# A change to a kernel

A Trainium2 kernel in raw Bass. Each change is traced through the code before it is run; then its result is given, and at the end why.

## The inputs

From the reference program:

~~~python
D_MODEL = 1024
BATCH = 1
SEQ = 256
DEPTH = 2
DEC_BATCH = 8
DEC_SEQ = 1
PAST_LEN = 1024
PAGE_SIZE = 128
N_A_LAYERS = DEPTH // 2
N_B_LAYERS = DEPTH - N_A_LAYERS
CHUNK = 128
D_A = D_MODEL
A_GROUPS = 8
A_GROUP_DIM = D_A // A_GROUPS
N_HEADS = 8
HEAD_DIM = D_MODEL // (2 * N_HEADS)
V_DIM = 2 * HEAD_DIM
ROT_DIM = HEAD_DIM // 4
ROPE_THETA = 500000.0
Q_BLOCK = 128
N_EXPERTS = 16
N_EXPERT_GROUPS = 4
EXPERTS_PER_GROUP = N_EXPERTS // N_EXPERT_GROUPS
TOP_K = 2
D_EXPERT = 512
DEEPNORM_ALPHA = (2 * DEPTH) ** 0.25
DEEPNORM_BETA = (8 * DEPTH) ** -0.25
LN_EPS = 1e-5
kernel_name = 'yoco_gmlp_diffattn_moe_step'
~~~

The reference program's inputs, by name, type and shape:

~~~text
x_prompt: float32 [1, 256, 1024]
x_sample: float32 [8, 1, 1024]
cache_k: float32 [80, 128, 8, 2, 64]
cache_v: float32 [80, 128, 8, 128]
page_table: int32 [8, 8]
c_prompt: float32 [1, 1024]
c_sample: float32 [8, 1024]
ada_w: float32 [2, 1024, 6144]
ada_b: float32 [2, 6144]
ln_g: float32 [2, 2, 1024]
ln_b: float32 [2, 2, 1024]
a_w_in: float32 [1, 1024, 2048]
a_ln_g: float32 [1, 1024]
a_ln_b: float32 [1, 1024]
a_w_s: float32 [1, 8, 128, 128]
a_b_s: float32 [1, 8, 128]
a_w_out: float32 [1, 1024, 1024]
kv_w_k: float32 [1024, 1024]
kv_w_v: float32 [1024, 1024]
b_w_q: float32 [1, 1024, 1024]
b_lam_q1: float32 [1, 64]
b_lam_k1: float32 [1, 64]
b_lam_q2: float32 [1, 64]
b_lam_k2: float32 [1, 64]
b_subln_g: float32 [1, 128]
b_w_o: float32 [1, 1024, 1024]
router_w: float32 [1024, 16]
router_bias: float32 [16]
moe_w_gate: float32 [2, 16, 1024, 512]
moe_w_up: float32 [2, 16, 1024, 512]
moe_w_down: float32 [2, 16, 512, 1024]
~~~

## The kernel

This version passes the check below. Parts that the changes do not touch are left out, as marked.

~~~python
import math
from contextlib import ExitStack, contextmanager
import numpy as np
import concourse.bass as bass
from concourse import mybir
F32 = mybir.dt.float32
I32 = mybir.dt.int32
ALU = mybir.AluOpType
ACT = mybir.ActivationFunctionType
AX = mybir.AxisListType
P = 128
D = 1024
C = D // P
TP = 256
NB = 8
T = TP + NB
DEPTH = 2
NE = 16
EG = 4
FE = 512
FB = FE // P
H = 8
HD = 64
# ... lines 24 to 27 left out
ROT = HD // 4
ALPHA = (2 * DEPTH) ** 0.25
EPS = 1e-5
LAM_INIT = 0.8 - 0.6 * math.exp(-0.3 * 1)
NEG = -1e30
# ... lines 33 to 41 stand in the diff
    k[:, K_ID:K_ID + P] = np.eye(P)
    half = ROT // 2
    for c in range(2):
        for i in range(half):
            a, b = c * HD + i, c * HD + half + i
# ... lines 47 to 64 stand in the diff
        self.sem, self.n, self.turn = sem, 0, None
    def add(self, k=1):
        self.n += k
        return self.value()
    def value(self, back=0):
        v = self.n - back
        return v if self.turn is None else self.turn + v
@contextmanager
def turns(eng, count, per):
    before = {t: t.n for t in per}
# ... lines 75 to 80 left out
        t.turn = None
        t.n = before[t] + k * count
def build(nc, a, o):
    with ExitStack() as ctx:
        def sb(name, shape, dt=F32):
            return ctx.enter_context(nc.sbuf_tensor(name, shape, dt))
        def sem(name):
            return ctx.enter_context(nc.semaphore(name))
        wring = sb("wring", [P, SLOTS, TILE])
        kst = sb("kst", [P, K_N])
# ... lines 91 to 99 stand in the diff
        wsT = sb("wsT", [P, 8, P])
        bsb = sb("bsb", [P, 8, P])
        ws00 = sb("ws00", [P, 8])
        rw = sb("rw", [P, C, NE])
# ... lines 104 to 112 stand in the diff
        lgT = sb("lgT", [NE, T])
        lg = sb("lg", [P, 3, NE])
        score = sb("score", [P, 3, NE])
        sel = sb("sel", [P, 3, NE])
        top = [sb(f"top{i}", [P, 3, NE]) for i in range(2)]
# ... lines 118 to 133 stand in the diff
        mrow = mrows[0:NR, :].rearrange("p (b n) -> p b n", b=2)
        psc = mrows[:, :].rearrange("p (j c s) -> p j c s", j=2, c=2)
# ... lines 136 to 139 left out
        smx = lamx[:, 2:4, :].rearrange("p a d -> p (a d)")
        wnew = lamx[:, 2, :].rearrange("p (b h) -> p b h", b=NB)
# ... lines 142 to 149 stand in the diff
        sS, sE = tokB[:, 0, :], tokB[:, 1, :]
        ksm = ws[:, :, :].rearrange("p g n -> p (g n)")
        osb = bsb[:, :, :].rearrange("p g n -> p (g n)")
        qtok = wsT[:, :, :].rearrange("p g n -> p (g n)")
        pj = [ctx.enter_context(nc.psum_tensor(f"pj{i}", [P, 512], F32)) for i in range(NBANK)]
        tb = [ctx.enter_context(nc.psum_tensor(f"tb{i}", [P, 512], F32)) for i in range(2)]
        st = [ctx.enter_context(nc.psum_tensor(f"st{i}", [P, T], F32)) for i in range(2)]
# ... lines 157 to 159 left out
        stored = {n: sem(f"{n}_stored") for n in ("cv", "kp", "ks", "vp", "vs", "yp", "ys")}
        pool_own = sem("pool_own")
        ws_masked = sem("ws_masked")
        c_silu = sem("c_silu")
        pj_done, pj_evac = sem("pj_done"), sem("pj_evac")
        tb_done, tb_evac = sem("tb_done"), sem("tb_evac")
        st_done = sem("st_done")
        dve_own = sem("dve_own")
        op_ready = sem("op_ready")
        act_in = sem("act_in")
# ... lines 170 to 176 stand in the diff
        @block.tensor
        def _(pe):
            g, b, sd = Tally(pj_done), Tally(tb_done), Tally(st_done)
            op, an, sqn = Tally(op_ready), Tally(a_ready), Tally(sq_ready)
            loads = [0] * SLOTS
            banks = [0]
            def loaded(s, k=1, turn=0):
                loads[s] += 16 * k
                pe.wait_ge(slot_in[s], turn + loads[s])
            def operand():
                pe.wait_ge(op_ready, op.add())
            def squares():
                pe.wait_ge(sq_ready, sqn.add())
            def group(rows, n, pairs):
# ... lines 191 to 199 left out
            def small(parts):
                if b.n >= 2:
                    pe.wait_ge(tb_evac, b.value(1))
                bank = tb[b.n % 2]
                for (rows, c0, n), fn in parts:
                    m = fn(bank[0:rows, c0:c0 + n])
                m.then_inc(tb_done, 1)
                b.add()
            def emptied():
                pe.wait_ge(tb_evac, b.value())
            def tr(src, rows=P):
                return lambda dst: pe.transpose(dst, src, ident[0:rows, 0:rows])
            def mm(lhsT, rhs, start=True, stop=True):
                return lambda dst: pe.matmul(dst, lhsT, rhs, start=start, stop=stop)
            def project(s, src, turn=0):
                loaded(s, turn=turn)
                w = wring[:, s, :].rearrange("p (k n) -> p k n", n=512)
                for f in range(4):
# ... lines 218 to 224 stand in the diff
            def norm(src):
                stat(src, 0)
                squares()
                stat(sqT, 1)
            def to_tokens(src):
                for q in range(2):
                    small([((NB, c * P, P), tr(src[:, 4 * q + c, TP:T])) for c in range(4)])
                for j in range(2):
                    for q in range(2):
                        small([((P, c * P, P), tr(src[:, 4 * q + c, j * P:(j + 1) * P])) for c in range(4)])
# ... lines 235 to 281 left out
            def moe(l):
                operand()
# ... lines 284 to 316 stand in the diff
            operand()
            for s in (0, 1, 3, 4):
# ... lines 319 to 407 left out
        def _(sp):
# ... lines 409 to 412 left out
            def load(s, src, groups, n=512):
                if free[s]:
                    sp.wait_ge(*free[s])
                sp.dma_start(slot(s, n), src).then_inc(slot_in[s], 16)
                done[0] += groups
                free[s] = (pj_done, done[0])
# ... lines 419 to 428 left out
            sp.dma_start(vrow[V_SUB:V_SUB + 1, :], a["b_subln_g"]).then_inc(rows_in, 16)
            sp.dma_start(arow, a["ada_b"].rearrange("l (c p) -> (l c) p", p=P)).then_inc(rows_in, 16)
            sp.dma_start(tokB[:], a["x_prompt"][0].rearrange("(j p) d -> p j d", p=P)).then_inc(x_in, 16)
            sp.dma_start(tokA[0:NB, 2, :], a["x_sample"].rearrange("b t d -> (b t) d")).then_inc(x_in, 16)
            for n in range(12):
                load(n % SLOTS, columns("ada_w", n, 0), 1)
            for n in range(4):
# ... lines 436 to 471 stand in the diff
            for s, n in ((3, 0), (4, 1)):
                load(s, columns("kv_w_v", n), 4)
# ... lines 474 to 503 left out
            for n in range(2):
                sp.wait_ge(pj_done, spread + 3 * (7 + n))
                sp.dma_start(slot(4 + n), columns("b_w_o", n, 0)).then_inc(slot_in[4 + n], 16)
            values = at["values"]
# ... lines 508 to 510 left out
                        pages(vals, t * 2 + (2 + seq), k, 2 * seq + k, pj_done, t * 4 + (values + 2 * (seq + 1)))
            free[0] = free[1] = (pj_done, values + 14)
# ... lines 513 to 519 stand in the diff
            sp.dma_start(o["y_sample"].rearrange("b t d -> (b t) d"), tokA[0:NB, 2, :]).then_inc(stored["ys"], 16)
            for n in stored:
                sp.wait_ge(stored[n], 16)
        @block.gpsimd
        def _(pool):
            pool.dma_start(ptab[:], a["page_table"].rearrange("(o b) n -> o (b n)", o=1)).then_inc(table_in, 16)
            pool.dma_start(ws[:], a["a_w_s"][0].rearrange("g i j -> i g j")).then_inc(small_in, 16)
            pool.dma_start(bsb[:], a["a_b_s"].to_broadcast([P, 8, P])).then_inc(small_in, 16)
# ... lines 528 to 530 left out
            pool.dma_start(rbias[:], a["router_bias"].rearrange("(o e) -> o e", o=1).to_broadcast([P, NE])).then_inc(small_in, 16)
# ... lines 532 to 560 stand in the diff
            sd = Tally(st_done)
            def square(src):
                act.wait_ge(act_in, inp.add())
                act.activation(sqT[:], src, ACT.Square).then_inc(sq_ready, 1)
# ... lines 565 to 571 stand in the diff
                evac(mrow[:, n % 2, :], rows=NR, n=512)
            act.wait_ge(rows_in, 16 * 8)
            act.activation(crow, crow, ACT.Silu).then_inc(c_silu, 1)
# ... lines 575 to 578 left out
            act.wait_ge(pool_own, 1)
            norm(zT)
            for f in range(C):
                evac(yT[:, f, :])
# ... lines 583 to 615 stand in the diff
                evac(abT[:, f, :])
# ... lines 617 to 621 left out
            for s in range(NB):
# ... lines 623 to 632 stand in the diff
                    act.wait_ge(act_in, inp.add())
                    act.activation(pex[:, j, 0, 0:n], psc[:, j, 0, 0:n], ACT.Exp, bias=pst[:, j, 0:1],
                                   accum_out=pst[:, j, 2:3]).then_inc(act_out, 1)
                    act.activation(pex[:, j, 1, 0:n], psc[:, j, 1, 0:n], ACT.Exp, bias=pst[:, j, 1:2],
                                   accum_out=pst[:, j, 3:4]).then_inc(act_out, 1)
                if h:
                    act.wait_ge(tb_done, at[f"rows{h - 1}"])
# ... lines 640 to 643 left out
            act.activation(yT[:], yT[:], ACT.Sqrt).then_inc(act_out, 1)
# ... lines 645 to 649 left out
            assert g.n == at["end"]
# ... lines 651 to 657 stand in the diff
                dve.wait_ge(dve_own, own.add())
            def last_empty():
                dve.wait_ge(tb_evac, tbe.value())
            def batch():
                dve.wait_ge(tb_done, tbe.value() + 1)
                return tb[tbe.n % 2]
            def empty(ins):
                ins.then_inc(tb_evac, 1)
                tbe.add()
            def ready(ins):
                ins.then_inc(op_ready, 1)
                dve.wait_ge(op_ready, op.add())
            def ask(ins):
                ins.then_inc(act_in, 1)
                inp.add()
            def answered(n=1):
                dve.wait_ge(act_out, out.add(n))
            def mod_rows(l, n):
                bank = batch()[:, 0:64].rearrange("p (c r) -> p c r", r=16)[:, :, 0:NR]
                plus = 1.0 if (n // 2) % 3 else 0.0
                bias = adabT[:, 48 * l + 4 * n:48 * l + 4 * n + 4].unsqueeze(2).to_broadcast([P, 4, NR])
# ... lines 679 to 685 left out
            def residual(gate, groups):
                link(dve.tensor_scalar(xT[:], xT[:], ALPHA, None, ALU.mult))
                if groups:
                    dve.wait_ge(pj_evac, groups)
                for c in range(C):
                    dve.scalar_tensor_tensor(yT[:, c, 0:TP], yT[:, c, 0:TP], mT[:, gate + c, 0:1], xT[:, c, 0:TP],
                                             ALU.mult, ALU.add)
                link(dve.tensor_tensor(yT[:, :, TP:T], yT[:, :, TP:T], mT[:, gate:gate + C, 1:NR], ALU.mult))
                ready(dve.tensor_tensor(yT[:, :, TP:T], yT[:, :, TP:T], xT[:, :, TP:T], ALU.add))
            def across(x):
# ... lines 696 to 702 stand in the diff
                link(dve.tensor_tensor(src, src, across(rs[:]), ALU.mult))
# ... lines 704 to 707 left out
            def tokens(sample, prompt):
                for q in range(2):
                    empty(dve.tensor_copy(sample[0:NB, q * 512:(q + 1) * 512], batch()[0:NB, :]))
# ... lines 711 to 716 stand in the diff
            empty(dve.tensor_copy(adabT[:], bank[:, P:P + 96]))
# ... lines 718 to 744 left out
            def reduce(dst, src, op):
                link(dve.tensor_reduce(dst, src, AX.X, op))
            def first_max(dst, src, keys, shape):
                reduce(one[:], src, ALU.max)
                link(dve.tensor_tensor(dst, src, one[:].to_broadcast(shape), ALU.is_equal))
                link(dve.tensor_tensor(dst, dst, keys, ALU.mult))
# ... lines 751 to 756 stand in the diff
                bank = batch()[:, 0:3 * NE].rearrange("p (j e) -> p j e", e=NE)
# ... lines 758 to 760 left out
                full = [P, 3, NE]
# ... lines 762 to 781 left out
                keys = kidx[:].unsqueeze(1).to_broadcast(full)
# ... lines 783 to 832 stand in the diff
                last_empty()
# ... lines 834 to 838 left out
            for q in range(2):
# ... lines 840 to 846 stand in the diff
            ask(dve.tensor_reduce(lams[0:1, 0:2].unsqueeze(2), lv[:, :, 0, :], AX.X, ALU.add))
# ... lines 848 to 875 left out
            m3 = smx.rearrange("p (b x) -> p b x", b=NB)
# ... lines 877 to 903 stand in the diff
                    bank = batch()
# ... lines 905 to 945 left out
def kernel(**inputs):
    import concourse.bacc as bacc
    from concourse.bass_utils import run_bass_kernel_spmd
# ... lines 949 to 954 stand in the diff
    build(nc, ins, outs)
    r = run_bass_kernel_spmd(nc, [arrays], core_ids=[0])
    return tuple(r.results[0][f"out_{n}"] for n, _ in _OUTS)
~~~

## The check

Each version is built for the chip and then run in the instruction-level simulator with its race detector on. The run must end, and the outputs must be finite and agree with the reference within bounds. A version can fail by a data race, a semaphore race, a deadlock, NaN or inf, wrong values, a read of memory that it has not written, or a refusal by the build. The simulator fills memory that was never written with NaN and refuses most reads of bytes that still belong to an earlier tile.

## Change 1, to the kernel above

~~~diff
--- before.py
+++ after.py
@@ -33,9 +33,15 @@
 SLOTS = 6
 TILE = 4096
 NBANK = 4
+TOP = 2
+SLOT_N = TOP * T
+SPAN = P
+PACK = SLOT_N + SPAN
+NK = -(-SLOT_N // P)
+LAST = SLOT_N - (NK - 1) * P
 NR = 1 + NB
-K_ID, K_ROT, K_ONE, K_MEAN, K_MASK, K_COS, K_SIN = 0, 128, 256, 384, 512, 768, 768 + T
-K_N = 768 + 2 * T
+K_ID, K_ROT, K_ONE, K_TRI, K_MASK, K_IOTA, K_PART = 0, 128, 256, 384, 512, 768, 768 + T
+K_N = 768 + T + 5
 V_LNG, V_LNB, V_AG, V_AB, V_SUB, V_N = 0, 32, 64, 72, 80, 81
 def constants():
     k = np.zeros((P, K_N), np.float32)
@@ -47,18 +53,24 @@
             k[b, K_ROT + a] = -1.0
             k[a, K_ROT + b] = 1.0
     k[:, K_ONE:K_ONE + P] = 1.0
-    k[:, K_MEAN:K_MEAN + P] = 1.0 / D
+    k[:, K_TRI:K_TRI + P] = np.arange(P)[:, None] < np.arange(P)[None, :]
+    k[:, K_IOTA:K_IOTA + T] = np.arange(T)
     k[:, K_MASK + P:K_MASK + 2 * P] = np.where(
         np.arange(P)[:, None] >= np.arange(P)[None, :], 0.0, NEG)
+    k[:, K_PART:K_PART + 5] = np.arange(P)[:, None] + P * np.arange(5)[None, :]
+    return k
+def rotary():
+    k = np.zeros((P, 2, T), np.float32)
+    half = ROT // 2
     inv = 1.0 / (np.float32(500000.0) ** (np.arange(0, ROT, 2, dtype=np.float32) / ROT))
     pos = np.concatenate([np.arange(TP), np.full(NB, PAST)]).astype(np.float32)
     ang = (pos[None, :] * inv.astype(np.float32)[:, None]).astype(np.float32)
-    k[:, K_COS:K_COS + T] = 1.0
+    k[:, 0] = 1.0
     for c in range(2):
         for r in range(2):
             a = c * HD + r * half
-            k[a:a + half, K_COS:K_COS + T] = np.cos(ang)
-            k[a:a + half, K_SIN:K_SIN + T] = np.sin(ang)
+            k[a:a + half, 0] = np.cos(ang)
+            k[a:a + half, 1] = np.sin(ang)
     return k
 class Tally:
     def __init__(self, sem):
@@ -91,9 +103,8 @@
         xT = sb("xT", [P, C, T])
         hT = sb("hT", [P, C, T])
         yT = sb("yT", [P, C, T])
-        sqT = sb("sqT", [P, C, T])
-        abT = sb("abT", [P, 2 * C, T])
-        cqT = sb("cqT", [P, C, T])
+        reg1 = sb("reg1", [P, C * PACK])
+        reg2 = sb("reg2", [P, C * PACK])
         tokA = sb("tokA", [P, 3, D])
         tokB = sb("tokB", [P, 2, D])
         ws = sb("ws", [P, 8, P])
@@ -104,9 +115,7 @@
         rbias = sb("rbias", [P, NE])
         vT = sb("vecT", [P, V_N])
         adabT = sb("adabT", [P, 96])
-        crows = sb("crows", [P, D])
         cT = sb("cT", [P, C, NR])
-        mrows = sb("mrows", [P, D])
         mT = sb("mT", [P, 48, NR])
         rs = sb("rs", [P, T])
         epsc = sb("epsc", [P, 1])
@@ -118,16 +127,40 @@
         key = sb("key", [P, 3, NE])
         pair = [sb(f"pair{i}", [P, 3, EG]) for i in range(4)]
         one = sb("one", [P, 3, 1])
+        stack = sb("stack", [P, 3, 4, NE])
+        sg = sb("sg", [P, 3, 6])
+        ncol = sb("ncol", [NE, 1])
+        pos = sb("pos", [P, 3, NE])
+        nrow = sb("nrow", [P, 2 * NE])
+        lim = sb("lim", [P, 2, NE])
+        starts = sb("starts", [1, 3 * NE + 1], I32)
+        startf = sb("startf", [1, 3 * NE + 1])
         kidx = sb("kidx", [P, NE])
-        kint = sb("kint", [P, NE], I32)
         ptab = sb("ptab", [1, NB * NPG], I32)
         lamx = sb("lamx", [P, 4, HD])
         lams = sb("lams", [1, 5])
         nlam = sb("nlam", [P, 1])
         subg = sb("subg", [P, 1])
         pst = sb("pst", [P, 2, 6])
-        snew = sb("snew", [P, NB, 16])
         scol = sb("scol", [P, 1])
+        abT = reg1[:, 0:2 * C * T].rearrange("p (c t) -> p c t", t=T)
+        crows = reg1[:, 2 * C * T:C * PACK]
+        cqT = reg2[:, 0:C * T].rearrange("p (c t) -> p c t", t=T)
+        sqT = reg2[:, C * T:2 * C * T].rearrange("p (c t) -> p c t", t=T)
+        mrows = reg2[:, 2 * C * T:C * PACK]
+        xg = reg1[:, :].rearrange("p (c n) -> p c n", n=PACK)
+        yg = reg2[:, :].rearrange("p (c n) -> p c n", n=PACK)
+        yr = reg1[:, 0:NK * D].rearrange("p (k n) -> p k n", n=D)
+        pick = yT[:, :, :].rearrange("p c t -> p (c t)")[:, 0:3 * SLOT_N].rearrange("p (j n) -> p j n", n=SLOT_N)
+        put = hT[:, :, :].rearrange("p c t -> p (c t)")[:, 0:NK * T].rearrange("p (k t) -> p k t", t=T)
+        piece = hT[:, :, :].rearrange("p c t -> p (c t)")[:, 0:2048].rearrange("p (b k n) -> p b k n", b=2, n=P)
+        flatB = tokB[:, :, :].rearrange("p b n -> p (b n)")
+        aT = flatB[:, 0:1024].rearrange("p (b f n) -> p b f n", b=2, n=P)
+        upT = flatB[:, 1024:1536].rearrange("p (f n) -> p f n", n=P)
+        sgB = flatB[:, 0:4 * T].rearrange("p (i t) -> p i t", t=T)
+        xe = tokA[:, 0:2, :].rearrange("p b (c n) -> p b c n", n=P)
+        cos, sin = flatB[:, 0:T], flatB[:, T:2 * T]
+        snew = stack[:, :, :, :].rearrange("p j i e -> p (j i) e")[:, 0:NB, :]
         vrow = tokA[0:V_N, 0, 0:P]
         arow = tokA[0:96, 0, P:2 * P]
         crow = crows[0:NR, :]
@@ -142,8 +175,6 @@
         srow = lamv[0:1, 0:2, :].rearrange("o a d -> o (a d)")
         uT = abT[:, 0:C, :]
         zT = abT[:, C:2 * C, :]
-        aT = cqT[:, :, :].rearrange("p (b f) t -> p b f t", b=2)
-        upT = tokB[:, :, :].rearrange("p b n -> p (b n)")[:, 0:FB * T].rearrange("p (f t) -> p f t", f=FB)
         ident = kst[:, K_ID:K_ID + P]
         qbc = yT[:, :, :].rearrange("p c t -> p (c t)")[:, 0:2 * D].rearrange("p (b n) -> p b n", b=2)
         prod = sqT[:, :, :].rearrange("p c t -> p (c t)")[:, 0:2 * D]
@@ -170,7 +201,11 @@
         act_out = sem("act_out")
         sq_ready = sem("sq_ready")
         a_ready = sem("a_ready")
-        acc_done = sem("acc_done")
+        xe_ready = sem("xe_ready")
+        yg_clear = sem("yg_clear")
+        rotary_in = sem("rotary_in")
+        routed = sem("routed")
+        more = [{n: sem(f"more{l}_{n}") for n in ("x", "piece", "done", "silu", "evac", "mask")} for l in range(DEPTH)]
         keys_used = sem("keys_used")
         at = {}
         block = ctx.enter_context(nc.Block())
@@ -218,7 +253,7 @@
                     group(P, T, [(w[:, k, f * P:(f + 1) * P], src[:, k, :]) for k in range(C)])
             def stat(src, which):
                 for k in range(C):
-                    m = pe.matmul(st[which][:, :], kst[:, K_MEAN:K_MEAN + P], src[:, k, :],
+                    m = pe.matmul(st[which][:, :], kst[:, K_ONE:K_ONE + P], src[:, k, :],
                                   start=(k == 0), stop=(k == C - 1))
                 m.then_inc(st_done, 1)
                 sd.add()
@@ -284,33 +319,105 @@
                 small([((NE, 0, T), mm(rw[:, k, :], hT[:, k, :], k == 0, k == C - 1)) for k in range(C)])
                 emptied()
                 small([((n, NE * j, NE), tr(lgT[:, j * P:j * P + n], NE)) for j, n in enumerate((P, P, NB))])
+                at[f"router{l}"] = b.n
+                to_tokens(hT)
                 operand()
-                small([((NE, P * j, n), tr(lg[0:n, j, :], n)) for j, n in enumerate((P, P, NB))])
+                tiles = (P, P, NB)
+                small([((NE, 0, 1), mm(key[0:n, j, :], kst[0:n, K_ONE:K_ONE + 1], j == 0, j == 2))
+                       for j, n in enumerate(tiles)])
                 emptied()
-                for e in range(NE):
-                    small([((P, 0, T), mm(ident[0:NE, e:e + 1].to_broadcast([NE, P]), lgT[:]))])
+                count = ncol[:, 0:1].to_broadcast([NE, P])
+                below = kst[0:NE, K_TRI:K_TRI + NE]
+                parts = []
+                for j, n in enumerate(tiles):
+                    at_j = (n, NE * j, NE)
+                    parts.append((at_j, mm(ncol[:, 0:1].to_broadcast([NE, n]), below, True, False)))
+                    for i in range(j):
+                        parts.append((at_j, mm(kst[:, K_ONE:K_ONE + n], key[:, i, :], False, False)))
+                    parts.append((at_j, mm(kst[0:n, K_TRI:K_TRI + n], key[0:n, j, :], False, True)))
+                parts.append(((P, 3 * NE, NE), mm(count, ident[0:NE, 0:NE])))
+                parts.append(((P, 4 * NE, NE), mm(count, below)))
+                small(parts)
+                operand()
+                for c in range(C):
+                    for half in range(2):
+                        group(P, T, [(tokA[0:n, j, c * P:(c + 1) * P], pick[0:n, j, half * T:(half + 1) * T])
+                                     for j, n in enumerate(tiles)])
                 at[f"moe{l}"] = g.n
+                xn = Tally(xe_ready)
+                xn.n = NE * l
+                def block4(s, n, blocks, src):
+                    w = wring[:, s, :].rearrange("p (k n) -> p k n", n=n)
+                    bank = pj[banks[0] % NBANK]
+                    banks[0] += 1
+                    pe.wait_ge(pj_evac, g.value(NBANK - 1))
+                    for i, f in enumerate(blocks):
+                        for k in range(4096 // n):
+                            m = pe.matmul(bank[:, i * P:(i + 1) * P], w[:, k, f * P:(f + 1) * P], src[:, k, :],
+                                          start=(k == 0), stop=(k == 4096 // n - 1))
+                    m.then_inc(pj_done, 1)
+                    g.add()
                 def step(s3, up, par, turn=0):
                     if up:
-                        project(s3, hT, turn)
-                        project(s3 + 1, hT, turn)
+                        pe.wait_ge(xe_ready, xn.add())
+                        for s in (s3, s3 + 1):
+                            loaded(s, turn=turn)
+                            block4(s, 512, range(FB), xe[:, int(s3 > 0), :, :])
                     if par is not None:
                         loaded(s3 + 2, turn=turn)
                         pe.wait_ge(a_ready, an.add())
-                        w = wring[:, s3 + 2, :].rearrange("p (k n) -> p k n", n=D)
-                        for d in range(C):
-                            group(P, T, [(w[:, k, d * P:(d + 1) * P], aT[:, par, k, :]) for k in range(FB)])
+                        for d in range(2):
+                            block4(s3 + 2, D, range(4 * d, 4 * d + 4), aT[:, par, :, :])
                 step(0, True, None)
                 step(3, True, 0)
                 step(0, True, 1)
-                with turns(pe, 6, {g: 32, an: 2}) as i:
+                with turns(pe, 6, {g: 8, an: 2, xn: 2}) as i:
                     step(3, True, 0, i * 16)
                     step(0, True, 1, i * 16)
                 for s in range(SLOTS):
                     loads[s] += 16 * 5
                 step(3, True, 0)
                 step(0, False, 1)
+                pe.wait_ge(pj_evac, g.n)
+                at[f"moe{l}_main"] = g.n
+                more_pe(l)
+                small([((6, P * j, n), tr(sg[0:n, j, :], n)) for j, n in enumerate(tiles)])
+                emptied()
+                for i in range(4):
+                    small([((P, 0, T), mm(ident[0:4, i:i + 1].to_broadcast([4, P]), lgT[0:4, :]))])
+                for k in range(NK):
+                    n = P if k < NK - 1 else LAST
+                    for q in range(2):
+                        small([((n, c * P, P), tr(yg[:, 4 * q + c, k * P:k * P + n])) for c in range(4)])
+                operand()
+                for c in range(C):
+                    group(P, T, [(yr[0:(P if k < NK - 1 else LAST), k, c * P:(c + 1) * P], put[0:(P if k < NK - 1 else LAST), k, :])
+                                 for k in range(NK)])
                 at[f"moe{l}_end"] = g.n
+            def more_pe(l):
+                m = more[l]
+                pe.wait_ge(routed, l + 1)
+                many = pe.value_load(starts[0:1, 3 * NE:3 * NE + 1], min_val=0, max_val=1)
+                with pe.If(many):
+                    x, p_, ev = Tally(m["x"]), Tally(m["piece"]), Tally(m["evac"])
+                    with turns(pe, NE, {x: 2, p_: 32 * 24, ev: 24}):
+                        for half in range(2):
+                            pe.wait_ge(m["x"], x.add())
+                            for rnd in range(12):
+                                pe.wait_ge(m["piece"], p_.add(32))
+                                if rnd < 4:
+                                    for b_ in range(2):
+                                        for k in range(C):
+                                            i = pe.matmul(pj[b_][:, 0:P], piece[:, b_, k, :], xe[:, 0, k, :],
+                                                          start=(k == 0), stop=(k == C - 1))
+                                else:
+                                    for k in range(FB):
+                                        i = pe.matmul(pj[0][:, 0:P], piece[:, k // 2, k % 2, :], aT[:, 0, k, :],
+                                                      start=(k == 0), stop=(k == FB - 1))
+                                i.then_inc(m["done"], 1)
+                                pe.wait_ge(m["evac"], ev.add())
+                with pe.Else():
+                    pe.nop()
             moe(0)
             operand()
             norm(yT)
@@ -436,36 +543,61 @@
                 load(n, columns("a_w_in", n, 0), 4)
             for n in range(2):
                 load(4 + n, columns("a_w_out", n, 0), 4)
+            def more_sp(l):
+                m = more[l]
+                sp.wait_ge(routed, l + 1)
+                many = sp.value_load(starts[0:1, 3 * NE:3 * NE + 1], min_val=0, max_val=1)
+                with sp.If(many):
+                    sp.wait_ge(pj_evac, at[f"moe{l}_main"])
+                    done = Tally(m["evac"])
+                    w = [a[n][l].rearrange("e (k p) n -> e p k n", p=P) for n in ("moe_w_gate", "moe_w_up", "moe_w_down")]
+                    with turns(sp, NE, {done: 24}) as e:
+                        for half in range(2):
+                            for rnd in range(12):
+                                for b_ in range(2):
+                                    if rnd < 4:
+                                        src = w[b_][bass.ds(e, 1), :, :, rnd * P:(rnd + 1) * P]
+                                        dst = piece[:, b_, :, :]
+                                    else:
+                                        src = w[2][bass.ds(e, 1), :, 2 * b_:2 * b_ + 2, (rnd - 4) * P:(rnd - 3) * P]
+                                        dst = piece[:, b_, 0:2, :]
+                                    sp.dma_start(dst, src.rearrange("a p k n -> p (a k) n")).then_inc(m["piece"], 16)
+                                sp.wait_ge(m["evac"], done.add())
+                with sp.Else():
+                    sp.nop()
             def moe_loads(l):
                 gate = a["moe_w_gate"][l].rearrange("e (k p) n -> e p k n", p=P)
                 up = a["moe_w_up"][l].rearrange("e (k p) n -> e p k n", p=P)
                 down = a["moe_w_down"][l].rearrange("e (k p) n -> e p k n", p=P)
                 def step(s, e):
                     if e < NE:
-                        load(s, gate[e], 4)
-                        load(s + 1, up[e], 4)
+                        load(s, gate[e], 1)
+                        load(s + 1, up[e], 1)
                     if e > 0:
-                        load(s + 2, down[e - 1], 8, D)
+                        load(s + 2, down[e - 1], 2, D)
+                done[0] = at[f"moe{l}"]
                 step(0, 0)
                 step(3, 1)
                 step(0, 2)
-                first = at[f"moe{l}"] + 8
+                first = at[f"moe{l}"] + 2
                 with sp.Fori(0, 6) as i:
                     for k in range(2):
                         s = 3 - 3 * k
                         e = i * 2 + (3 + k)
-                        for slot_, src, n, used in ((s, gate[bass.ds(e, 1)], 512, 4), (s + 1, up[bass.ds(e, 1)], 512, 8),
-                                                    (s + 2, down[bass.ds(e - 1, 1)], D, 16)):
-                            sp.wait_ge(pj_done, i * 32 + (first + 16 * k + used))
+                        for slot_, src, n, used in ((s, gate[bass.ds(e, 1)], 512, 1), (s + 1, up[bass.ds(e, 1)], 512, 2),
+                                                    (s + 2, down[bass.ds(e - 1, 1)], D, 4)):
+                            sp.wait_ge(pj_done, i * 8 + (first + 4 * k + used))
                             sp.dma_start(slot(slot_, n), src.rearrange("a p k n -> p (a k) n")).then_inc(slot_in[slot_], 16)
-                last = first + 16 * 13
-                done[0] = last + 16
+                last = first + 4 * 13
+                done[0] = last + 4
                 for k, s in ((-1, 3), (0, 0)):
-                    for j, used in enumerate((4, 8, 16)):
-                        free[s + j] = (pj_done, last + 16 * k + used)
+                    for j, used in enumerate((1, 2, 4)):
+                        free[s + j] = (pj_done, last + 4 * k + used)
                 step(3, 15)
                 step(0, 16)
-                assert done[0] == at[f"moe{l}_end"]
+                assert done[0] == at[f"moe{l}_main"]
+                more_sp(l)
+                done[0] = at[f"moe{l}_end"]
             moe_loads(0)
             for s, n in ((0, 0), (1, 1)):
                 load(s, columns("kv_w_k", n), 4)
@@ -513,7 +645,6 @@
             free[2] = free[3] = (pj_done, values + 16)
             free[4] = (pj_done, values + 20)
             free[5] = (pj_done, values + 24)
-            done[0] = values + 24
             moe_loads(1)
             sp.wait_ge(tb_evac, at["y_tok"])
             sp.dma_start(o["y_prompt"][0].rearrange("(j p) d -> p j d", p=P), tokA[:, 0:2, :]).then_inc(stored["yp"], 16)
@@ -532,29 +663,37 @@
             for n, name in enumerate(("b_lam_q1", "b_lam_k1", "b_lam_q2", "b_lam_k2")):
                 pool.dma_start(lamv[:, n, :], a[name]).then_inc(small_in, 16)
             pool.memset(epsc[:], EPS).then_inc(pool_own, 1)
-            pool.iota(kint[:], pattern=[[-1, NE]], base=NE, channel_multiplier=0).then_inc(pool_own, 1)
+            kint = stack[:, 0, 0, :].bitcast(I32)
+            pool.iota(kint, pattern=[[-1, NE]], base=NE, channel_multiplier=0).then_inc(pool_own, 1)
             pool.wait_ge(pool_own, 2)
-            pool.tensor_copy(kidx[:], kint[:]).then_inc(pool_own, 1)
+            pool.tensor_copy(kidx[:], kint).then_inc(pool_own, 1)
             pool.wait_ge(small_in, 16 * 9)
             pool.affine_select(out=ws[:], in_=ws[:], compare_op=ALU.is_ge, fill=0.0, base=0,
                                pattern=[[0, 8], [-1, P]], channel_multiplier=1).then_inc(ws_masked, 1)
             pool.wait_ge(tb_evac, at["v_tok"])
             pool.dma_start(o["chunk_v_sample"].rearrange("l b t d -> (l b t) d"), tokA[0:NB, 2, :]).then_inc(stored["cv"], 16)
+            def clear(l):
+                pool.wait_ge(tb_evac, at[f"router{l}"])
+                pool.memset(reg2[:], 0.0).then_inc(yg_clear, 1)
+            clear(0)
+            pool.wait_ge(tb_evac, at["turn1_0"])
+            pool.dma_start(flatB[:, 0:2 * T], a["rotary"].rearrange("p a t -> p (a t)")).then_inc(rotary_in, 16)
             pool.wait_ge(tb_evac, at["k_tok"])
             pool.dma_start(o["k_prompt"][0].rearrange("(j p) h c d -> p j (h c d)", p=P), tokB[:]).then_inc(stored["kp"], 16)
             pool.dma_start(o["k_sample"].rearrange("b t h c d -> (b t) (h c d)"), ksm[0:NB, :]).then_inc(stored["ks"], 16)
             pool.wait_ge(tb_evac, at["v2_tok"])
             pool.dma_start(o["v_prompt"][0].rearrange("(j p) h e -> p j (h e)", p=P), tokA[:, 0:2, :]).then_inc(stored["vp"], 16)
             pool.dma_start(o["v_sample"].rearrange("b t h e -> (b t) (h e)"), tokA[0:NB, 2, :]).then_inc(stored["vs"], 16)
+            clear(1)
         @block.scalar
         def _(act):
-            g, inp, an, acc = Tally(pj_evac), Tally(act_in), Tally(a_ready), Tally(acc_done)
+            g, inp, an = Tally(pj_evac), Tally(act_in), Tally(a_ready)
             banks = [0]
             def evac(dst, func=ACT.Copy, rows=P, n=T):
                 bank = pj[banks[0] % NBANK]
                 banks[0] += 1
                 act.wait_ge(pj_done, g.add())
-                act.activation(dst, bank[0:rows, 0:n], func).then_inc(pj_evac, 1)
+                act.activation(dst, bank[0:rows, 0:n] if n < 512 or rows < P else bank[:, :].rearrange("p (f n) -> p f n", n=P), func).then_inc(pj_evac, 1)
             def answer(dst, src, func, **kw):
                 act.wait_ge(act_in, inp.add())
                 act.activation(dst, src, func, **kw).then_inc(act_out, 1)
@@ -565,7 +704,7 @@
             def norm(src):
                 square(src)
                 act.wait_ge(st_done, sd.add(2))
-                act.activation(rs[:], st[1][:, :], ACT.Sqrt, bias=epsc[:, 0:1]).then_inc(act_out, 1)
+                act.activation(rs[:], st[1][:, :], ACT.Sqrt, bias=epsc[:, 0:1], scale=1.0 / D).then_inc(act_out, 1)
             def rows(l, n):
                 if n >= 2:
                     act.wait_ge(tb_done, at[f"turn{l}_{n - 2}"])
@@ -583,33 +722,49 @@
             norm(yT[:])
             def moe(l):
                 answer(score[:], lg[:], ACT.Exp)
+                for c in range(C):
+                    for half in range(2):
+                        evac(xg[:, c, half * T:(half + 1) * T])
+                act.wait_ge(routed, l + 1)
+                act.wait_ge(yg_clear, l + 1)
                 def up(par, wait):
-                    for f in range(FB):
-                        evac(aT[:, par, f, :], ACT.Silu)
+                    evac(aT[:, par, :, :], ACT.Silu, n=512)
                     if wait:
                         act.wait_ge(a_ready, an.add())
-                    for f in range(FB):
-                        evac(upT[:, f, :])
-                def down(wait):
-                    if wait:
-                        act.wait_ge(acc_done, acc.add())
-                    for d in range(C):
-                        evac(sqT[:, d, :])
+                    evac(upT, n=512)
+                def down(e):
+                    first = act.value_load(starts[0:1, bass.ds(e, 1)], min_val=0, max_val=SLOT_N)
+                    for d in range(2):
+                        evac(yg[:, 4 * d:4 * d + 4, bass.ds(first, P)], n=512)
                 up(0, False)
                 up(1, True)
-                down(False)
+                down(0)
                 up(0, True)
-                down(True)
-                with turns(act, 6, {g: 32, an: 2, acc: 2}):
+                down(1)
+                with turns(act, 6, {g: 8, an: 2}) as i:
                     up(1, True)
-                    down(True)
+                    down(i * 2 + 2)
                     up(0, True)
-                    down(True)
+                    down(i * 2 + 3)
                 up(1, True)
-                down(True)
-                down(True)
+                down(14)
+                act.wait_ge(pj_evac, g.value())
+                down(15)
                 an.add()
-                acc.add()
+                m = more[l]
+                many = act.value_load(starts[0:1, 3 * NE:3 * NE + 1], min_val=0, max_val=1)
+                with act.If(many):
+                    done = Tally(m["done"])
+                    with turns(act, NE, {done: 24}):
+                        for half in range(2):
+                            for rnd in range(4):
+                                act.wait_ge(m["done"], done.add())
+                                act.activation(aT[:, 0, rnd, :], pj[0][:, 0:P], ACT.Silu).then_inc(m["silu"], 1)
+                            done.add(8)
+                with act.Else():
+                    act.nop()
+                for c in range(C):
+                    evac(yT[:, c, :])
             moe(0)
             norm(yT[:])
             for f in range(2 * C):
@@ -623,10 +778,10 @@
                 if s >= 2:
                     act.wait_ge(keys_used, 2 * (s - 1))
                 for n in range(2):
-                    evac(qbc[:, s % 2, n * 512:(n + 1) * 512], n=512)
+                    evac(qbc[:, s % 2, n * 512:(n + 1) * 512].rearrange("p (f n) -> p f n", n=P), n=512)
                 rows(1, 4 + s)
             answer(sE, sE, ACT.Exp)
-            answer(snew[:], snew[:], ACT.Exp)
+            answer(snew, snew, ACT.Exp)
             for h in range(H):
                 for j in range(2):
                     n = (j + 1) * P
@@ -651,7 +806,7 @@
         @block.vector
         def _(dve):
             own, tbe, op, inp, out = Tally(dve_own), Tally(tb_evac), Tally(op_ready), Tally(act_in), Tally(act_out)
-            an, acc, gp = Tally(a_ready), Tally(acc_done), Tally(pj_evac)
+            an, gp = Tally(a_ready), Tally(pj_evac)
             sd = Tally(st_done)
             def link(ins):
                 ins.then_inc(dve_own, 1)
@@ -696,7 +851,7 @@
                 return x.unsqueeze(1).to_broadcast([P, C, T])
             def norm(src, dst, g0, b0):
                 dve.wait_ge(st_done, sd.add())
-                ask(dve.tensor_tensor(src, src, across(st[0][:, :]), ALU.subtract))
+                ask(dve.scalar_tensor_tensor(src, across(st[0][:, :]), -1.0 / D, src, ALU.mult, ALU.add))
                 sd.add()
                 answered()
                 link(dve.reciprocal(rs[:], rs[:]))
@@ -711,6 +866,7 @@
                 for j in range(2):
                     for q in range(2):
                         empty(dve.tensor_copy(prompt[:, j, q * 512:(q + 1) * 512], batch()[:, :]))
+            dve.memset(pos[:], 0.0)
             link(dve.memset(lg[:], 0.0))
             bank = batch()
             link(dve.tensor_copy(vT[:], bank[:, 0:V_N]))
@@ -751,6 +907,33 @@
                 reduce(one[:], dst, ALU.max)
                 link(dve.tensor_tensor(dst, dst, one[:].to_broadcast(shape), ALU.is_equal))
             dve.wait_ge(pool_own, 3)
+            def more_dve(l):
+                m = more[l]
+                many = dve.value_load(starts[0:1, 3 * NE:3 * NE + 1], min_val=0, max_val=1)
+                with dve.If(many):
+                    done, silu, ev, x, ms = (Tally(m[n]) for n in ("done", "silu", "evac", "x", "mask"))
+                    with turns(dve, NE, {done: 24, silu: 8, ev: 24, x: 2, ms: 18}) as e:
+                        for half in range(2):
+                            first = dve.value_load(starts[0:1, bass.ds(e + NE * (half + 1), 1)], min_val=0, max_val=SLOT_N)
+                            dve.tensor_scalar(upT[:, 0, :], kst[:, K_IOTA:K_IOTA + P], lim[:, half, bass.ds(e, 1)], None,
+                                              ALU.is_lt).then_inc(m["mask"], 1)
+                            dve.wait_ge(m["mask"], ms.add())
+                            dve.tensor_copy(xe[:, 0, :, :], xg[:, :, bass.ds(first, P)]).then_inc(m["x"], 1)
+                            x.add()
+                            for rnd in range(12):
+                                dve.wait_ge(m["done"], done.add())
+                                if rnd < 4:
+                                    dve.wait_ge(m["silu"], silu.add())
+                                    i = dve.tensor_tensor(aT[:, 0, rnd, :], aT[:, 0, rnd, :], pj[1][:, 0:P], ALU.mult)
+                                else:
+                                    dve.tensor_tensor(upT[:, 1, :], pj[0][:, 0:P], upT[:, 0, :], ALU.mult).then_inc(m["mask"], 1)
+                                    dve.wait_ge(m["mask"], ms.add())
+                                    row = yg[:, rnd - 4:rnd - 3, bass.ds(first, P)]
+                                    i = dve.tensor_tensor(row, row, upT[:, 1:2, :], ALU.add)
+                                i.then_inc(m["evac"], 1)
+                                dve.wait_ge(m["evac"], ev.add())
+                with dve.Else():
+                    dve.nop()
             def moe(l):
                 modulate(24, 32)
                 empty(dve.tensor_copy(lgT[:], batch()[0:NE, 0:T]))
@@ -783,50 +966,97 @@
                 first_max(top[0][:], sel[:], keys, full)
                 link(dve.scalar_tensor_tensor(sel[:], top[0][:], 2 * NEG, sel[:], ALU.mult, ALU.add))
                 first_max(top[1][:], sel[:], keys, full)
-                link(dve.tensor_tensor(top[0][:], top[0][:], top[1][:], ALU.add))
-                link(dve.tensor_tensor(score[:], score[:], top[0][:], ALU.mult))
+                ready(dve.tensor_tensor(key[:], top[0][:], top[1][:], ALU.add))
+                for n in (("cv",), ("vp", "vs"))[l]:
+                    dve.wait_ge(stored[n], 16)
+                tokens(tokA[:, 2, :], tokA)
+                empty(dve.tensor_copy(ncol[:], batch()[0:NE, 0:1]))
+                link(dve.tensor_tensor(score[:], score[:], key[:], ALU.mult))
                 reduce(one[:], score[:], ALU.add)
                 link(dve.reciprocal(one[:], one[:]))
-                ready(dve.tensor_tensor(lg[:], score[:], one[:].to_broadcast(full), ALU.mult))
-                empty(dve.tensor_copy(lgT[:], batch()[0:NE, 0:T]))
-                for e in range(NE):
-                    empty(dve.tensor_copy(abT[:, e, :], batch()[:, 0:T]))
+                link(dve.tensor_tensor(score[:], score[:], one[:].to_broadcast(full), ALU.mult))
+                bank = batch()
+                dve.tensor_copy(pos[:, 0:2, :], bank[:, 0:2 * NE].rearrange("p (j e) -> p j e", e=NE))
+                dve.tensor_copy(pos[0:NB, 2, :], bank[0:NB, 2 * NE:3 * NE])
+                empty(dve.tensor_copy(nrow[:], bank[:, 3 * NE:5 * NE]))
                 last_empty()
-                link(dve.memset(yT[:], 0.0))
+                for i in range(2):
+                    dve.tensor_tensor(stack[:, :, i, :], top[i][:], pos[:], ALU.mult)
+                    link(dve.tensor_tensor(stack[:, :, 2 + i, :], top[i][:], score[:], ALU.mult))
+                reduce(sg[:, :, 0:4].unsqueeze(3), stack[:], ALU.add)
+                link(dve.tensor_scalar(sg[:, :, 4:6], sg[:, :, 0:2], -float(T), None, ALU.add))
+                for j in range(3):
+                    for half in range(2):
+                        at_h = pick[:, j, half * T:(half + 1) * T]
+                        s0 = 4 * half
+                        iota = kst[:, K_IOTA:K_IOTA + T]
+                        link(dve.tensor_scalar(at_h, iota, sg[:, j, s0:s0 + 1], None, ALU.is_equal))
+                        i = dve.scalar_tensor_tensor(at_h, iota, sg[:, j, s0 + 1:s0 + 2], at_h, ALU.is_equal, ALU.add)
+                ready(i)
+                dve.tensor_copy(startf[:, 0:NE], nrow[0:1, NE:2 * NE])
+                for k in range(2):
+                    dve.tensor_scalar(startf[:, NE * (k + 1):NE * (k + 2)], nrow[0:1, NE:2 * NE], float(SPAN * (k + 1)),
+                                      float(SLOT_N), ALU.add, ALU.min)
+                    dve.tensor_scalar(lim[:, k, :], nrow[:, 0:NE], -float(SPAN * (k + 1)), None, ALU.add)
+                reduce(startf[:, 3 * NE:3 * NE + 1], nrow[0:1, 0:NE], ALU.max)
+                link(dve.tensor_scalar(startf[:, 3 * NE:3 * NE + 1], startf[:, 3 * NE:3 * NE + 1], float(SPAN), None, ALU.is_gt))
+                dve.tensor_copy(starts[:], startf[:]).then_inc(routed, 1)
+                dve.wait_ge(routed, l + 1)
+                link(dve.memset(xg[:, :, SLOT_N:PACK], 0.0))
+                dve.wait_ge(pj_evac, at[f"moe{l}"])
                 gp.n = at[f"moe{l}"]
-                def gated(par, e):
-                    dve.wait_ge(pj_evac, gp.add(8))
-                    link(dve.tensor_tensor(aT[:, par, :, :], aT[:, par, :, :], upT, ALU.mult))
-                    dve.tensor_tensor(aT[:, par, :, :], aT[:, par, :, :], abT[:, bass.ds(e, 1), :].to_broadcast([P, FB, T]),
-                                      ALU.mult).then_inc(a_ready, 1)
+                xn = Tally(xe_ready)
+                xn.n = NE * l
+                def gather(par, e):
+                    first = dve.value_load(starts[0:1, bass.ds(e, 1)], min_val=0, max_val=SLOT_N)
+                    dve.tensor_copy(xe[:, par, :, :], xg[:, :, bass.ds(first, P)]).then_inc(xe_ready, 1)
+                    xn.add()
+                def gated(par, groups):
+                    dve.wait_ge(pj_evac, gp.add(groups))
+                    dve.tensor_tensor(aT[:, par, :, :], aT[:, par, :, :], upT, ALU.mult).then_inc(a_ready, 1)
                     an.add()
-                def added():
-                    dve.wait_ge(pj_evac, gp.add(8))
-                    dve.tensor_tensor(yT[:], yT[:], sqT[:], ALU.add).then_inc(acc_done, 1)
-                    dve.wait_ge(acc_done, acc.add())
-                gated(0, 0)
-                gated(1, 1)
-                added()
+                gather(0, 0)
+                gather(1, 1)
                 gated(0, 2)
-                added()
-                with turns(dve, 6, {gp: 32, own: 2, an: 2, acc: 2}) as i:
-                    gated(1, i * 2 + 3)
-                    added()
-                    gated(0, i * 2 + 4)
-                    added()
-                gated(1, 15)
-                added()
-                added()
-                residual(40, None)
+                gather(0, 2)
+                gated(1, 2)
+                gather(1, 3)
+                gated(0, 4)
+                gather(0, 4)
+                with turns(dve, 6, {gp: 8, an: 2, xn: 2}) as i:
+                    gated(1, 4)
+                    gather(1, i * 2 + 5)
+                    gated(0, 4)
+                    gather(0, i * 2 + 6)
+                gated(1, 4)
+                dve.wait_ge(pj_evac, gp.add(4))
+                assert gp.n == at[f"moe{l}_main"]
+                more_dve(l)
+                empty(dve.tensor_copy(lgT[0:6, :], batch()[0:6, 0:T]))
+                for i in range(4):
+                    empty(dve.tensor_copy(sgB[:, i, :], batch()[:, 0:T]))
+                for k in range(NK):
+                    n = P if k < NK - 1 else LAST
+                    for q in range(2):
+                        empty(dve.tensor_copy(yr[0:n, k, q * 512:(q + 1) * 512], batch()[0:n, :]))
+                last_empty()
+                for k in range(NK):
+                    mine = kst[:, K_PART + k:K_PART + k + 1]
+                    dve.scalar_tensor_tensor(put[:, k, :], sgB[:, 0, :], mine, sgB[:, 2, :], ALU.is_equal, ALU.mult)
+                    link(dve.scalar_tensor_tensor(rs[:], sgB[:, 1, :], mine, sgB[:, 3, :], ALU.is_equal, ALU.mult))
+                    i = dve.tensor_tensor(put[:, k, :], put[:, k, :], rs[:], ALU.add)
+                    if k < NK - 1:
+                        link(i)
+                ready(i)
+                residual(40, at[f"moe{l}_end"])
             moe(0)
             ready(norm(yT[:], xT, V_LNG + 8, V_LNB + 8))
             for n in range(4):
                 mod_rows(1, n)
             last_empty()
             modulate(0, 8)
-            cos = kst[:, K_COS:K_COS + T]
-            sin = kst[:, K_SIN:K_SIN + T]
-            for x in (uT, cqT[:]):
+            dve.wait_ge(rotary_in, 16)
+            for x in (uT, cqT):
                 for h in range(H):
                     turned = sqT[:, h, :]
                     empty(dve.tensor_tensor(turned, batch()[:, 0:T], sin, ALU.mult))
@@ -840,7 +1070,7 @@
                 empty(dve.tensor_scalar(qtok[0:NB, q * 512:(q + 1) * 512], batch()[0:NB, :], HD ** -0.5, None, ALU.mult))
             ready(dve.tensor_tensor(rs[:, 0:64].rearrange("p (h b) -> p h b", b=NB), cqT[:, :, TP:T], uT[:, :, TP:T], ALU.mult))
             for c in range(2):
-                empty(dve.tensor_scalar(snew[:].rearrange("p b (h c) -> p c h b", c=2)[:, c],
+                empty(dve.tensor_scalar(snew.rearrange("p b (h c) -> p c h b", c=2)[:, c],
                                         batch()[:, 0:64].rearrange("p (h b) -> p h b", b=NB), HD ** -0.5, None, ALU.mult))
             lv = lamv.rearrange("o (a b) d -> o a b d", b=2)
             link(dve.tensor_tensor(lv[:, :, 0, :], lv[:, :, 0, :], lv[:, :, 1, :], ALU.mult))
@@ -877,27 +1107,27 @@
             ready(dve.tensor_reduce(m3, by_page, AX.X, ALU.max))
             empty(dve.tensor_reduce(scol[:], batch()[:, 0:P], AX.X, ALU.max))
             empty(dve.tensor_copy(srow, batch()[0:1, 0:P]))
-            empty(dve.tensor_tensor(m3, batch()[:, 0:P].rearrange("p (b x) -> p b x", b=NB), snew[:], ALU.max))
+            empty(dve.tensor_tensor(m3, batch()[:, 0:P].rearrange("p (b x) -> p b x", b=NB), snew, ALU.max))
             last_empty()
             e4 = sE.rearrange("p (b g x) -> p b g x", b=NB, g=NPG)
             wide = [P, NB, NPG, 16]
             ask(dve.tensor_tensor(e4, sS.rearrange("p (b g x) -> p b g x", b=NB, g=NPG),
                                   m3.unsqueeze(2).to_broadcast(wide), ALU.subtract))
-            ask(dve.tensor_tensor(snew[:], snew[:], m3, ALU.subtract))
+            ask(dve.tensor_tensor(snew, snew, m3, ALU.subtract))
             dve.wait_ge(act_in, inp.value())
             answered()
             ready(dve.tensor_reduce(m3, sE.rearrange("p (b g x) -> p b x g", b=NB, g=NPG), AX.X, ALU.add))
             answered()
-            empty(dve.tensor_tensor(m3, batch()[:, 0:P].rearrange("p (b x) -> p b x", b=NB), snew[:], ALU.add))
+            empty(dve.tensor_tensor(m3, batch()[:, 0:P].rearrange("p (b x) -> p b x", b=NB), snew, ALU.add))
             last_empty()
             link(dve.reciprocal(smx, smx))
             odd = smx.rearrange("p (x c) -> p x c", c=2)[:, :, 1:2]
             link(dve.tensor_scalar(odd, odd, nlam[:, 0:1], None, ALU.mult))
             dve.tensor_tensor(e4, e4, m3.unsqueeze(2).to_broadcast(wide), ALU.mult)
-            link(dve.tensor_tensor(snew[:], snew[:], m3, ALU.mult))
+            link(dve.tensor_tensor(snew, snew, m3, ALU.mult))
             e5 = sE.rearrange("p (b x c) -> p b x c", b=NB, c=2)
             dve.tensor_tensor(sW.rearrange("p b g h -> p b (g h)"), e5[:, :, :, 0], e5[:, :, :, 1], ALU.add)
-            n4 = snew[:].rearrange("p b (h c) -> p b h c", c=2)
+            n4 = snew.rearrange("p b (h c) -> p b h c", c=2)
             ready(dve.tensor_tensor(wnew, n4[:, :, :, 0], n4[:, :, :, 1], ALU.add))
             for h in range(H):
                 for c in range(2):
@@ -949,6 +1179,7 @@
     nc = bacc.Bacc("TRN2", target_bir_lowering=False, num_devices=1)
     arrays = {f"in_{n}": np.ascontiguousarray(v) for n, v in inputs.items()}
     arrays["in_consts"] = constants()
+    arrays["in_rotary"] = rotary()
     ins = {n[3:]: nc.dram_tensor(n, v.shape, mybir.dt.from_np(v.dtype), kind="ExternalInput").ap()
            for n, v in arrays.items()}
     outs = {n: nc.dram_tensor(f"out_{n}", s, F32, kind="ExternalOutput").ap() for n, s in _OUTS}
~~~

### Trace

1. The hunks, in order.
   - Constants: SLOT_N 528, PACK 656, NK 5, LAST 16; K_MEAN, K_COS and K_SIN go, and K_TRI, K_IOTA and K_PART come. `rotary()` becomes an input.
   - Buffers: `reg1` and `reg2` replace `sqT`, `abT`, `cqT`, `crows`, `mrows`; views `xg`, `yg`, `yr`, `pick`, `put`, `piece`, `aT`, `upT`, `sgB`, `xe`, `snew`; small tiles `stack`, `sg`, `pos`, `starts` and others.
   - Semaphores: `acc_done` goes; `xe_ready`, `yg_clear`, `rotary_in`, `routed`, `more` come.
   - PE: norm by K_ONE; `moe` packs tokens by expert, runs 128-wide blocks, then un-packs; `more_pe`.
   - SP: `more_sp`, new group counts in `moe_loads`.
   - Pool: `clear`, rotary load, `kint` in `stack`.
   - ACT: four-block `evac`, `down(e)` at a loaded offset, norm scale.
   - DVE: routing, `gather`, `gated`, `more_dve`, unpacking.

2. Views. `reg1` holds 8*656 = 5248 floats; `abT` takes 0..4224 and `crows` 1024, ending at 5248. `reg2` is cut 2112 + 2112 + 1024 = 5248. The two total exactly the five removed tiles, 10496 floats, so only the small tiles add space, against 259 columns saved in `kst`. `pick` needs 1584 of 2112 floats, `put` 1320, `piece` 2048, `yr` 5120 of 5248. All fit.

3. Norm. The matmul now sums, DVE applies `-1.0 / D` in `scalar_tensor_tensor(src, across(st[0]...), -1.0 / D, src, ALU.mult, ALU.add)`, and ACT uses `scale=1.0 / D` with the bias EPS. The Trainium skill's ScalarE page gives func(scale*in + bias), so this is sqrt(var + eps). Same result as before; one PSUM tensor input only.

4. Routing ranks. Could several matmul groups in one bank disturb each other? Each tile's group starts with True and runs to its end before the next start, on disjoint columns; the PSUM page says a start clears bits, not data. `below` is 1 where e' < e, so the first term is the expert's start; ones times earlier `key` tiles and the strict triangle add the rank. For j=2 only 8 rows are used. The DVE copies `pos[0:NB, 2, :]`, with the rest zeroed by `memset(pos)`. This closes.

5. Transpose-bank order. PE: router, its transposes, six `to_tokens`, the count, the parts, then `sg`, four broadcasts, ten `yr` batches. DVE: lgT, bank, `tokens` (six), ncol, bank, then lgT[0:6], four sgB, ten yr. The counts agree. `ready` calls beyond the opening one and before `residual`: key, pick, put; PE's later `operand()` calls are three too.

6. Clearing. Does `memset(reg2)` hit a live `sqT` or `mrows`? The pool waits `tb_evac` for `router{l}`, which follows the norm statistics and layer-0 rows on PE; ACT waits `yg_clear` before writing `yg`. Rotary goes to `flatB` after `turn1_0`, which DVE reaches only after its last `sgB` read, and DVE waits `rotary_in` 16. Lines around the layer-1 rows are left out, but the waits printed cover these.

7. Group counts per layer after the packing's 16. PE: step(0,True,None) 2, step(3,True,0) 4, step(0,True,1) 4, six trips of 8 = 48, then 4, then 2: 64 = 16 experts * 4. SP: `first` = moe + 2, `last` = first + 52, `done[0]` = last + 4, then step(3,15) adds 4 and step(0,16) adds 2: moe + 2 + 52 + 4 + 6 = moe + 64, matching the assert. Eight groups per trip keep the 4-bank phase.

8. `gp` on DVE: gated(0,2) at 2, gated(1,2) at 4, gated(0,4) at 8, trips add 8 each to 56, gated(1,4) 60, final 4 gives 64. `gated` runs 3 + 12 + 1 = 16 times, matching the 16 `a_ready` waits of PE.

9. `xe_ready` on PE. `pe.wait_ge(xe_ready, xn.add())` runs for each up: 1 + 1 + 1 before the loop, 12 in it, 1 after: 16 per layer. `xn.n = NE * l`, so layer 0 waits 1..16 and layer 1 waits 17..32.

10. `xe_ready` on DVE. Calls before the loop: gather(0,0), (1,1), (0,2), (1,3), (0,4): five. The loop: `gather(1, i * 2 + 5)` and `gather(0, i * 2 + 6)`. Trip 0 gives 5 and 6, trip 3 gives 11 and 12, trip 5 gives 15 and 16. That is 12 more, 17 in all, each with `.then_inc(xe_ready, 1)`. Expert 16 does not exist.

11. Does the extra gather hurt in layer 0? It loads `starts[0, 16]`, a clamped value at most 528, so `xg` is read inside 656. It overwrites `xe[0]` after gated(0,4) has waited for expert 14's evacuations, the last PE use of `xe[0]`. Nothing in layer 0 breaks, but `xe_ready` ends at 17, not 16.

12. Layer 1. Does the first wait still hold PE back? It asks for 17, and the semaphore is at 17 from layer 0. PE passes `xe_ready` at once. Is there another order? `loaded(s)` is a weight DMA. `block4` waits `pj_evac` at `g.value(3)`, the 13th of the 16 packing groups, an ACT event. DVE's `gather(0, 0)` waits `dve.wait_ge(pj_evac, at["moe1"])`, all 16 groups. So nothing orders PE's read of `xe[:, 0]` after DVE's write of those bytes.

13. What is read instead? `tokA[:, 0, :]` holds the layer-1 tokens written by `tokens(tokA[:, 2, :], tokA)`, finite but wrong, and the DVE write overlaps. Expert 1's wait for 18 is met by the gather of expert 0, and so on: every layer-1 expert is one gather early. The 16 matched waits of layer 0 do not correct this, as `xn.n` is reset to `NE * l` and DVE's own `xn` is never waited on.

14. Remaining places, briefly. `down(e)` writes 128 columns overlapping the next expert's; they run in expert order on ACT, with an explicit wait before down(15). The unpacking multiplies `put` with `yr` on matching partitions, 16 rows for k = 4. The overflow branch needs a count above 128.

15. Weighing. No refusal by the build or gap in initialisation was found. The off-by-one in `xe_ready` is met in layer 1 on every run: PE's read of `xe` and DVE's copy into it are unordered. The increments all come from DVE in order, so it is the memory access that the race detector should report, ahead of any value comparison. The forecast is a data race.

Verdict before the run: it fails with a data race (chance of passing: 4 in 100).

### Result

The version failed with a data race.

~~~text
RaceCondition: Single-core race (core 0)
WRITE(tokA) without proper synchronization with prior op READ(tokA) which is PE instruction #3083, but this WRITE is only synchronized with PE instructions through #3074.
Prior Instruction I-3127 :  PE Matmult out=[dt.float32@pj0_set+128:[[512, 128], [1, 128]]] in=[dt.float32@tokA_set:[[3072, 128], [1, 128]], dt.float32@wring_set+128:[[24576, 128], [1, 128]]] start_tensor_calc=True stop_tensor_calc=False tile_size=(128, 128) tile_position=(0, 0) 
Current Instruction I-8387 : DVE TensorCopy out=[dt.float32@tokA_set:[[3072, 128], [1, 1024]]] in=[dt.float32@reg1_set:R[DVE_tmp_8390][[5248, 128], [656, 8], [1, 128]]]  update:S[xe_ready]++1
~~~

## Trying a fix

Step 12 found this. The WRITE is the `gather` copy of I-8387 into `xe[:, 0]`, which increments `xe_ready`. The READ is #3083 (I-3127), `block4` with i=1 on slot 0. The WRITE's ordering stops at #3074, one instruction before the eight i=0 matmuls.

~~~diff
--- before.py
+++ after.py
@@ -1023,10 +1023,9 @@
                 gather(1, 3)
                 gated(0, 4)
-                gather(0, 4)
                 with turns(dve, 6, {gp: 8, an: 2, xn: 2}) as i:
+                    gather(0, i * 2 + 4)
                     gated(1, 4)
                     gather(1, i * 2 + 5)
                     gated(0, 4)
-                    gather(0, i * 2 + 6)
                 gated(1, 4)
                 dve.wait_ge(pj_evac, gp.add(4))
~~~

DVE now gathers experts 0 to 3 before the loop and 4 to 15 in it, 16 per layer, so `xe_ready` enters layer 1 at 16 and PE's wait for 17 holds. The order of `gated` and `gather` stays as it was, and only expert 16 goes, so no wait starves. The layer-1 blocks, unpacking and output values may still hide a second fault, though they repeat layer 0's counts. A pass is likely. Chance of passing: 87 in 100.

The patched version passed the check.

The patched version passed, which confirms that 16 gathers a layer order PE's reads of `xe` in the simulator; it was not run on a chip. The patch cures the fault. It gives up only the unused gather for expert 16: the sequence of `gather` and `gated` calls is otherwise the same, and no wait was added.

## Why change 1 failed

The deciding rule comes from the code: each layer's increments of `xe_ready` must equal the 16 that `xn.n = NE * l` assumes. Before the change, the experts' matmuls read `hT` directly, after `operand()`, so no per-expert copy had to be counted.

A chip is open to the same disorder: no semaphore holds PE back until that copy is done, and the Trainium skill's overview says engines synchronize only through semaphores. Not run there.

The trace in hindsight. The forecast before the first run was right. Steps 9 to 12 decided it and hold. So do the counts that the repair leans on: 64 groups a layer in step 7 and `gp` reaching 64 in step 8.

Step 6 rested partly on left-out lines: where `turn1_0` is set and PE's part of the layer-1 rows are not printed, and "the waits printed cover these" was a guess there. The pass of the patched version, with only the gather schedule altered, settles that doubt for the simulator, as it does the bank order of step 5. No second fault showed.

To carry over. When a pipelined loop's semaphore count is carried into a second pass from a fixed base such as `NE * l`, count every increment over prologue, loop and tail against that base; one surplus prefetch can satisfy the next pass's first wait.
